# A change to a kernel

A Trainium2 kernel in Tile for eight cores. Each change is traced through the code before it is run; then its result is given, and at the end why.

## The inputs

From the reference program:

~~~python
D_MODEL = 1024
BATCH = 1
SEQ = 1024
DEPTH = 1
CHUNK = 64
N_MEM = 256
EPS = 1e-6
GLA_HEADS = 4
GLA_DK = 64
GLA_DV = 128
GLA_WIDTH = GLA_HEADS * GLA_DV
GLA_KW = GLA_HEADS * GLA_DK
GATE_RANK = 16
GATE_TAU = 16.0
SG_WIDTH = D_MODEL - GLA_WIDTH
SG_GROUPS = 4
SG_GROUP_CH = SG_WIDTH // SG_GROUPS
SG_BLOCK = 128
X_HEADS = 4
X_HEAD_DIM = D_MODEL // X_HEADS
D_FF = -(-8 * D_MODEL // (3 * 256)) * 256
OFF_Q = 0
OFF_K = OFF_Q + GLA_KW
OFF_V = OFF_K + GLA_KW
OFF_G = OFF_V + GLA_WIDTH
OFF_A = OFF_G + GLA_WIDTH
OFF_U = OFF_A + GATE_RANK
OFF_SV = OFF_U + SG_WIDTH
D_IN = OFF_SV + SG_WIDTH
kernel_name = "hybrid_gla_gmlp_memxattn_sandwich"
_drawn_inputs = setup_float32
def setup_float32(seed: int = 0) -> dict:
    key = jax.random.key(0)
    ks = jax.random.split(key, 24)
    L = DEPTH
    def w(k, shape, fan_in):
        return jax.random.normal(k, shape, jnp.float32) * (fan_in ** -0.5)
    def gain(k, shape):
        return 1.0 + 0.02 * jax.random.normal(k, shape, jnp.float32)
    def small(k, shape):
        return 0.02 * jax.random.normal(k, shape, jnp.float32)
    return {
        "x": jax.random.normal(ks[0], (BATCH, SEQ, D_MODEL), jnp.float32),
        "mem": jax.random.normal(ks[1], (BATCH, N_MEM, D_MODEL), jnp.float32),
        "norm_mix_pre": gain(ks[2], (L, D_MODEL)),
        "w_in": w(ks[3], (L, D_MODEL, D_IN), D_MODEL),
        "w_gate_up": w(ks[4], (L, GATE_RANK, GLA_KW), GATE_RANK),
        "b_gate": 0.5 + 0.1 * jax.random.normal(ks[5], (L, GLA_KW), jnp.float32),
        "gla_onorm": gain(ks[6], (L, GLA_WIDTH)),
        "sg_ln_g": gain(ks[7], (L, SG_WIDTH)),
        "sg_ln_b": small(ks[8], (L, SG_WIDTH)),
        "w_spatial": 0.5 * w(ks[9], (L, SG_GROUPS, SG_BLOCK, SG_BLOCK), SG_BLOCK),
        "b_spatial": gain(ks[10], (L, SG_GROUPS, SG_BLOCK)),
        "w_out": w(ks[11], (L, GLA_WIDTH + SG_WIDTH, D_MODEL), GLA_WIDTH + SG_WIDTH),
        "norm_mix_post": gain(ks[12], (L, D_MODEL)),
        "norm_x_pre": gain(ks[13], (L, D_MODEL)),
        "norm_mem": gain(ks[14], (L, D_MODEL)),
        "w_xq": w(ks[15], (L, D_MODEL, D_MODEL), D_MODEL),
        "w_xkv": w(ks[16], (L, D_MODEL, 2 * D_MODEL), D_MODEL),
        "w_xo": w(ks[17], (L, D_MODEL, D_MODEL), D_MODEL),
        "norm_x_post": gain(ks[18], (L, D_MODEL)),
        "norm_ffn_pre": gain(ks[19], (L, D_MODEL)),
        "w_ffn_gu": w(ks[20], (L, D_MODEL, 2 * D_FF), D_MODEL),
        "w_ffn_down": w(ks[21], (L, D_FF, D_MODEL), D_FF),
        "norm_ffn_post": gain(ks[22], (L, D_MODEL)),
    }
def setup_float32(seed=0):
    import zlib
    import numpy as np
    out = dict(_drawn_inputs(seed))
    spreads = {}
    factors = {'gla_onorm': 5.458,
     'sg_ln_g': 8.0,
     'sg_ln_b': 8.0,
     'b_spatial': 5.197,
     'norm_mix_post': 3.613,
     'norm_x_pre': 4.205,
     'norm_mem': 2.992,
     'norm_x_post': 13.821,
     'norm_ffn_pre': 11.247,
     'norm_ffn_post': 22.961}
    for name, (base, spread) in spreads.items():
        noise = np.random.default_rng([zlib.crc32(name.encode()), seed]).standard_normal(out[name].shape)
        drawn = base * np.exp(spread * noise) if base else spread * noise
        out[name] = __import__('jax').numpy.asarray(drawn.astype(out[name].dtype))
    for name, factor in factors.items():
        out[name] = (out[name] * factor).astype(out[name].dtype)
    return out
def setup_inputs():
    return {k: jnp.asarray(v).astype(jnp.bfloat16) for k, v in setup_float32(0).items()}
~~~

## The kernel

This version passes the check below. Lines that stand in the diff are not repeated here, as marked.

~~~python
# ... lines 1 to 6 stand in the diff
AF = mybir.ActivationFunctionType
ALU = mybir.AluOpType
AX = mybir.AxisListType
ET = mybir.EngineType
# ... lines 11 to 23 stand in the diff
    t = np.arange(128)
# ... lines 25 to 39 stand in the diff
            rk[r, :, j] = 1.0 if (7 - j) < r else 0.0
        d = np.ones(8)
        d[0] = 0
        rk[r, :, 8:16] = d
        rk[r, :, 16:24] = d
        rk[r, :, 24] = 1.0 if r < 4 else 0.0
        rk[r, :, 25] = 1.0 if r >= 4 else 0.0
    return cf, cb, rk
def kernel(tc, ins, outs):
    nc = tc.nc
    cf_np, cb_np, rk_np = _tables()
    cf_d = nc.inline_tensor(cf_np, name="cf_tab")
# ... lines 52 to 63 stand in the diff
        if tag is None:
            return sb.tile(shape, dt, name=name)
        return sb.tile(shape, dt, name=name, tag=tag, bufs=bufs)
    def PS(name="ps"):
        return pp.tile([128, 512], F32, tag="ps", name=name, bufs=5)
    def PT(name="pt", dt=F16):
        return pp.tile([128, 8, 128], dt, tag="pt", name=name, bufs=2)
    def ld(dst, src):
        i = nc.sync.dma_start(out=dst, in_=src)
        if hold[0] is not None:
            tc.add_manual_dep(i.ins, hold[0].ins.name, DEP, reason="pace")
            hold[0] = None
        return i
    def ldg(dst, src):
        return nc.gpsimd.dma_start(out=dst, in_=src)
    V, A, G, P = nc.vector, nc.scalar, nc.gpsimd, nc.tensor
    zt = T([128, 512], BF, "zt")
    V.memset(zt[:], 0.0)
    idle = pp.tile([128, 512], F32, tag="idle", name="idle", bufs=1)
    def warm(n):
        for _ in range(n):
            P.matmul(idle[:], zt[:, 0:128], zt[:], start=True, stop=True)
    st8 = T([128, 8, 260], F16, "st8")
    kv8 = T([128, 8, 512], F16, "kv8")
    cm1 = tc.collective(replica_groups=GROUPS, shared_outs=[st8[:], kv8[:]], sems=2)
    c1 = cm1.__enter__()
# ... lines 90 to 97 stand in the diff
    ld(idh[:], ch_d[:, :])
# ... lines 99 to 131 stand in the diff
    V.memset(B[:], 0.0)
    junk = T([128, 1024], BF, "junk")
    A.preload_act_table_set("natural_log_exp_and_others")
    epst = T([128, 2], F32, "epst")
    V.memset(epst[:, 0:1], EPS)
    V.memset(epst[:, 1:2], 256.0 * EPS)
    def rstd(ss, name, scale, eps, w=1, on_pool=True):
        m = T([128, w], F32, name + "_m")
        (G if on_pool else V).tensor_scalar(m[:], ss, scale, eps, ALU.mult, ALU.add)
        r = T([128, w], F32, name + "_r")
        G.tensor_tensor(r[:], m[:], mhalf[:, 0:w], op=ALU.pow)
        return r
    def rstd_a(ss, name, scale, bias, w=1, shift=0.0):
        m = T([128, w], F32, name + "_m")
        A.activation(m[:], ss, AF.Ln, bias=bias, scale=scale)
        r = T([128, w], F32, name + "_r")
        A.activation(r[:], m[:], AF.Exp, bias=shift, scale=-0.5)
        return r
    ssx = T([128, 1], F32, "ssx")
    A.activation(junk[:], x_t[:], AF.Square, accum_out=ssx[:])
    rx = rstd_a(ssx[:], "x", 1.0 / 1024, epst[:, 0:1])
    xn = T([128, 1024], F16, "xn", "t1", 1)
    V.tensor_scalar_mul(xn[:], x_t[:], rx[:])
    gcol0 = T([128, 8], F32, "gcol0")
    gps0 = PT("gps0", BF)
    warm(4)
    P.transpose(gps0[:, 0, 0:8], r0[:], ident[0:8, 0:8])
    warm(4)
    A.activation(gcol0[:], gps0[:, 0, 0:8], AF.Copy)
    gcol = T([128, 32], F32, "gcol")
    def bc(g, n, w=128):
        return g.unsqueeze(2).to_broadcast([128, n, w])
    def transpose_scaled(src, gap, dst, name, split=2):
        n = 8 // split
        for hh in range(split):
            p = PT(name)
            for k in range(n):
                kk = hh * n + k
                P.transpose(p[:, k, :], src[:, kk * 128:kk * 128 + 128], idh[:])
            V.tensor_tensor(dst[:, hh * n:hh * n + n, :], p[:, 0:n, :], bc(gap[:, hh * n:hh * n + n], n), op=ALU.mult)
    xT = T([128, 8, 128], F16, "xT", "xT", 3)
    transpose_scaled(xn, gcol0, xT, "xTp")
    warm(2)
    pa = PS("pa")
    for k in range(8):
        P.matmul(pa[0:16, 0:128], w_a[:, k, 0:16], xT[:, k, :], start=(k == 0), stop=(k == 7))
    alrT = T([16, 128], F16, "alrT")
    V.tensor_copy(alrT[:], pa[0:16, 0:128])
    warm(2)
    pz = PS("pz")
    P.matmul(pz[:, 0:256], alrT[:], w_gup[:], start=True, stop=True)
    pk = PS("pk")
    for k in range(8):
        P.matmul(pk[:, 0:256], xT[:, k, :], w_k[:, k, :], start=(k == 0), stop=(k == 7))
    z = T([128, 256], F32, "z")
    V.tensor_tensor(z[:], pz[:, 0:256], bgate[:], op=ALU.add)
    az = T([128, 256], F32, "az")
    A.activation(az[:], z[:], AF.Abs)
    ez = T([128, 256], F32, "ez")
    A.activation(ez[:], az[:], AF.Exp, scale=-1.0)
    lz = T([128, 256], F32, "lz")
    A.activation(lz[:], ez[:], AF.Ln, bias=1.0)
    la = T([128, 256], F32, "la")
    V.scalar_tensor_tensor(la[:], z[:], 0.0, lz[:], ALU.min, ALU.subtract)
    pv = PS("pv")
    for k in range(2):
        P.matmul(pv[:, :], xT[:, k, :], w_v[:, k, :], start=(k == 0), stop=False)
    pd = PS("pd")
    P.matmul(pd[:, 0:256], mdec, la[:], start=True, stop=True)
    for p in range(2):
        P.matmul(pd[:, 256 + 2 * p:258 + 2 * p], la[:, 128 * p:128 * p + 128], cind, start=True, stop=True)
    dec = T([128, 256], F32, "dec")
    A.activation(dec[:], pd[:, 0:256], AF.Exp, scale=1.0 / 16)
    kd = T([128, 256], F16, "kd")
    V.tensor_tensor(kd[:], pk[:, 0:256], dec[:], op=ALU.mult)
    ac = T([128, 2, 2], F32, "ac")
    A.activation(ac[:].rearrange("p a b -> p (a b)"), pd[:, 256:260], AF.Exp, scale=1.0 / 16)
    st = T([128, 260], F16, "st")
    lat = T([128, 2, 2], F32, "lat")
    V.tensor_copy(lat[:].rearrange("p a b -> p (a b)"), pd[:, 256:260])
    lt = T([128, 2], F32, "lt")
    V.tensor_tensor(lt[:], lat[:, :, 0], lat[:, :, 1], op=ALU.add)
    V.tensor_copy(st[:, 256:258], lt[:])
    V.tensor_tensor(st[:, 258:260], lt[:], st[:, 256:258], op=ALU.subtract)
    atot = T([128, 2], F32, "atot")
    A.activation(atot[:], lt[:], AF.Exp, scale=1.0 / 16)
    for k in range(2, 8):
        P.matmul(pv[:, :], xT[:, k, :], w_v[:, k, :], start=False, stop=(k == 7))
    v = T([128, 512], F16, "v")
    A.activation(v[:, 0:256], pv[:, 0:256], AF.Copy)
    V.tensor_copy(v[:, 256:512], pv[:, 256:512])
    pu = [PS("pu0"), PS("pu1")]
    for c in range(2):
        for h in range(4):
            p, hh = h // 2, h % 2
            P.matmul(pu[c][64 * hh:64 * hh + 64, 128 * p:128 * p + 128],
                     kd[64 * c:64 * c + 64, 64 * h:64 * h + 64],
                     v[64 * c:64 * c + 64, 128 * h:128 * h + 128], start=True, stop=True)
    u0 = T([128, 256], F32, "u0")
    A.activation(u0[:], pu[0][:, 0:256], AF.Copy)
    for p in range(2):
        s = slice(128 * p, 128 * p + 128)
        last = V.scalar_tensor_tensor(st[:, s], u0[:, s], ac[:, p, 1:2], pu[1][:, s], ALU.mult, ALU.add)
    inc = c1.remote_dma_broadcast_einops(st8[:], st[:], remote_sem=c1.sems[0], repeat="R p f -> S p R f")
    c1.wait_inc(c1.sems[0], inc, acquire=[st8[:]])
    def bload(nm, n):
        t = T([128, n], BF, "b_" + nm)
        ld(t[:], ins[nm][0].partition_broadcast(128))
# ... lines 240 to 267 stand in the diff
    scl = T([128, 1], F32, "scl")
    V.reciprocal(scl[:], isc[:])
    isc2 = T([128, 1], F32, "isc2")
    V.scalar_tensor_tensor(isc2[:], isc[:], 1.0 / 1024, isc[:], ALU.mult, ALU.mult)
    xs = T([128, 1024], F16, "xs")
    V.tensor_scalar_mul(xs[:], x_t[:], scl[:])
    lnisc = T([128, 1], F32, "lnisc")
    A.activation(lnisc[:], isc[:], AF.Ln)
    lnscl = T([128, 1], F32, "lnscl")
    V.tensor_scalar_mul(lnscl[:], lnisc[:], -1.0)
    lnisc16 = T([128, 1], F32, "lnisc16")
    V.tensor_scalar_add(lnisc16[:], lnisc[:], -float(np.log(16.0)))
    gps = PT("gps", BF)
    P.transpose(gps[:, 0, 0:32], rows[:], ident[0:32, 0:32])
    V.tensor_copy(gcol[:], gps[:, 0, 0:32])
    gm = T([128, 2, 8], F32, "gm")
    for i in range(2):
        G.tensor_scalar_mul(gm[:, i], gcol[:, 8:16], rk[:, 24 + i:25 + i])
    pq = PS("pq")
    for p in range(2):
        for k in range(8):
            P.matmul(pq[:, 128 * p:128 * p + 128], w_q[:, k, 128 * p:128 * p + 128], xT[:, k, :], start=(k == 0), stop=(k == 7))
    qT = T([128, 2, 128], F16, "qT")
    V.tensor_copy(qT[:].rearrange("p a b -> p (a b)"), pq[:, 0:256])
    pg = PS("pg")
    for k in range(8):
        P.matmul(pg[:], xT[:, k, :], w_g[:, k, :], start=(k == 0), stop=(k == 7))
    psv = PS("psv")
    for k in range(8):
        P.matmul(psv[:], xT[:, k, :], w_sv[:, k, :], start=(k == 0), stop=(k == 7))
    lav = T([128, 8, 2], F32, "lav")
    V.tensor_tensor(lav[:], st8[:, :, 256:258], st8[:, :, 258:260], op=ALU.add)
    for p in range(2):
        V.tensor_tensor(B[:, p, 1:8], lav[:, 7:0:-1, p], rk[:, 0:7], op=ALU.mult)
    E = T([128, 16], F32, "E")
    V.tensor_tensor_scan(E[:], rk[:, 8:24], B[:].rearrange("p a b -> p (a b)"), 0.0, ALU.mult, ALU.add)
    W = T([128, 2, 8], F32, "W")
    A.activation(W[:].rearrange("p a b -> p (a b)"), E[:], AF.Exp, scale=1.0 / 16)
    A.preload_act_table_set("gelu_apprx_tanh_and_others")
    for p in range(2):
        V.tensor_tensor(W[:, p, :], W[:, p, :], rk[:, 0:8], op=ALU.mult)
    us = T([128, 7, 256], F16, "us", "m4", 3)
    psin = PS("psin")
    for j in (4, 0, 1, 5, 2, 3, 6):
        for p in range(2):
            s = slice(128 * p, 128 * p + 128)
            (G if j in (4, 5, 6) and p else V).tensor_scalar_mul(us[:, j, s], st8[:, j, s], W[:, p, 7 - j:8 - j])
    for i, j in enumerate((0, 1, 4, 2, 3, 5, 6)):
        P.matmul(psin[:, 0:256], idh[:], us[:, j, :], start=(i == 0), stop=(i == 6))
    S = [T([128, 256], F16, "S0"), T([128, 256], F16, "S1")]
    for c in range(2):
        for p in range(2):
            s = slice(128 * p, 128 * p + 128)
            V.scalar_tensor_tensor(S[c][:, s], psin[:, s], ac[:, p, 0:1] if c == 0 else atot[:, p:p + 1],
                                   u0[:, s] if c == 0 else st[:, s], ALU.mult, ALU.add)
    mix = T([128, 1024], F16, "mix")
    sv = T([128, 512], F32, "sv")
    A.activation(sv[:], psv[:], AF.Gelu_apprx_tanh)
    th = T([128, 512], F16, "th")
    A.activation(th[:], pg[:], AF.Tanh, scale=0.5)
    pu2 = PS("pu2")
    for k in range(8):
        P.matmul(pu2[:, 0:240], xT[:, k, :], w_a[:, k, 16:256], start=(k == 0), stop=(k == 7))
    for k in range(8):
        P.matmul(pu2[:, 240:512], xT[:, k, :], w_u1[:, k, :], start=(k == 0), stop=(k == 7))
    po = [PS("po0"), PS("po1")]
    for c in range(2):
        for h in range(4):
            p, hh = h // 2, h % 2
            P.matmul(po[hh][64 * c:64 * c + 64, 128 * p:128 * p + 128],
                     qT[64 * hh:64 * hh + 64, p, 64 * c:64 * c + 64],
                     S[c][64 * hh:64 * hh + 64, 128 * p:128 * p + 128], start=True, stop=True)
    sso = T([128, 4], F32, "sso")
    for h in range(4):
        p, hh = h // 2, h % 2
        A.activation(junk[:, 0:128], po[hh][:, 128 * p:128 * p + 128], AF.Square, accum_out=sso[:, h:h + 1])
    ug = T([128, 512], F16, "ug")
    A.activation(ug[:], pu2[:], AF.Gelu_apprx_tanh)
    A.preload_act_table_set("natural_log_exp_and_others")
    bs = T([128, 6], F32, "bs")
    V.bn_stats(bs[:], sv[:])
    ba = T([128, 2], F32, "ba")
    V.bn_aggr(ba[:], bs[:])
    rsv = rstd(ba[:, 1:2], "sv", 1.0, EPS)
    ro = rstd(sso[:], "o", 256.0 / (64.0 * 128.0), 256.0 * EPS, w=4)
    gs = T([128, 512], F16, "gs")
    V.scalar_tensor_tensor(gs[:], th[:], 1.0, pg[:], ALU.add, ALU.mult)
    pw = PT("pw", BF)
    for g in range(4):
        P.transpose(pw[:, g, :], ws[:, g, :], ident)
    wsT = T([128, 4, 128], BF, "wsT")
    V.tensor_copy(wsT[:], pw[:, 0:4, :])
    V.memset(wsT[64:128, :, 0:64], 0.0)
    svn = T([128, 512], F16, "svn")
    V.tensor_scalar(svn[:], sv[:], ba[:, 0:1], rsv[:], ALU.subtract, ALU.mult)
    V.tensor_mul(svn[:], svn[:], lng[:])
    V.tensor_add(svn[:], svn[:], lnb[:])
    pzz = PS("pzz")
    for g in range(4):
        P.matmul(pzz[:, 128 * g:128 * g + 128], wsT[:, g, :], svn[:, 128 * g:128 * g + 128], start=True, stop=True)
    ssm = T([128, 2], F32, "ssm")
    memn = T([128, 2, 1024], F16, "memn", "m4", 3)
    memT = T([128, 8, 256], F16, "memT", "m4", 3)
    for t in range(2):
        A.activation(junk[:], mem[:, t, :], AF.Square, accum_out=ssm[:, t:t + 1])
    rm = rstd_a(ssm[:], "mem", 1.0 / 1024, epst[:, 0:1], w=2)
    wkg = T([128, 2, 8, 256], F16, "wkg")
    for i in range(2):
        G.tensor_tensor(wkg[:, i], w_kv[:], bc(gm[:, i], 8, 256), op=ALU.mult)
    for h in range(4):
        p, hh = h // 2, h % 2
        V.scalar_tensor_tensor(mix[:, 128 * h:128 * h + 128], po[hh][:, 128 * p:128 * p + 128], ro[:, h:h + 1],
                               gs[:, 128 * h:128 * h + 128], ALU.mult, ALU.mult)
    for g in range(4):
        s = slice(128 * g, 128 * g + 128)
        V.scalar_tensor_tensor(mix[:, 512 + 128 * g:640 + 128 * g], pzz[:, s], gcol[:, 28 + g:29 + g], ug[:, s], ALU.add, ALU.mult)
    for t in range(2):
        V.tensor_scalar_mul(memn[:, t, :], mem[:, t, :], rm[:, t:t + 1])
    mixT = T([128, 8, 128], F16, "mixT", "xT", 3)
    pm2 = PT("pm2")
    for k in range(4):
        P.transpose(pm2[:, k, :], mix[:, 128 * k:128 * k + 128], idh[:])
    V.tensor_tensor(mixT[:, 0:4, :], pm2[:, 0:4, :], bc(gcol[:, 24:28], 4), op=ALU.mult)
    pm = PT("pm")
# ... lines 392 to 402 stand in the diff
            for k in range(8):
                P.matmul(ps[n][:], lhs[:, k, :], w[n][:, k, :], start=(k == 0), stop=(k == 7))
        return ps
    def diag(name, s1, s2=None):
        d = T([128, 128], F16, name)
        if s2 is None:
            V.tensor_scalar_mul(d[:], idh[:], s1)
        else:
            V.tensor_scalar(d[:], idh[:], s1, s2, ALU.mult, ALU.mult)
        return d
    def post_head(ps, gb, name, other=None):
        ss2 = T([128, 2], F32, name + "_ss2")
        t1 = T([128, 1024], F16, name + "_t1", "t1", 1)
        b0 = T([128, 1], F32, name + "_b0")
        for n in range(2):
            s = slice(512 * n, 512 * n + 512)
            A.activation(junk[:, s], ps[n][:], AF.Square, accum_out=ss2[:, n:n + 1])
            if n == 0:
                G.tensor_scalar(b0[:], ss2[:, 0:1], 1.0 / 1024, EPS, ALU.mult, ALU.add)
            V.tensor_mul(t1[:, s], ps[n][:], gb[:, s])
        rsc = rstd_a(ss2[:, 1:2], name, 1.0 / 1024, b0[:], shift=lnscl[:])
        return t1, ss2, rsc
    def mm_T(dst, terms, gap, name):
        for hh in range(2):
            p = PS(name)
            for k in range(4):
                kk = hh * 4 + k
                for i, (src, d) in enumerate(terms):
# ... lines 431 to 436 stand in the diff
            P.matmul(pka[:, 256 * t:256 * t + 256], wkg[:, 0, k, 128 * t:128 * t + 128], memT[:, k, :], start=(k == 0), stop=False)
        for k in range(8):
            P.matmul(pka[:, 256 * t:256 * t + 256], memT[:, k, 128 * t:128 * t + 128], wkg[:, 1, k, :], start=False, stop=(k == 7))
    t1, _, rsc = post_head(pj, gpm, "x1")
    d1 = diag("d1", rsc[:])
    x1T = T([128, 8, 128], F16, "x1T", "xT", 3)
    mm_T(x1T, [(xs, idh[:]), (t1, d1[:])], gcol[:, 0:8], "x1Tp")
    kv = T([128, 512], F16, "kv")
    lastkv = A.activation(kv[:], pka[:], AF.Copy)
    inc = c1.remote_dma_broadcast_einops(kv8[:], kv[:], remote_sem=c1.sems[1], repeat="R p f -> S p R f")
# ... lines 447 to 464 stand in the diff
        V.scalar_tensor_tensor(ys[:, s], t1[:, s], rsc[:], xs[:, s], ALU.mult, ALU.add)
    sy = T([128, 1], F32, "sy")
    A.activation(junk[:], ys[:], AF.Square, accum_out=sy[:])
    s16 = rstd_a(sy[:], "x1y", isc2[:], epst[:, 0:1], shift=lnisc16[:])
    ns16 = T([128, 1], F32, "ns16")
    V.tensor_scalar_mul(ns16[:], s16[:], -1.0)
    xqT = T([128, 8, 128], F16, "xqT")
    pxq = [PS("pxq0"), PS("pxq1")]
    pscs = []
    def xq(hb, js):
        for j in js:
            for k in range(8):
                P.matmul(pxq[hb][:, 128 * j:128 * j + 128], w_xq[hb][:, k, 128 * j:128 * j + 128], x1T[:, k, :], start=(k == 0), stop=(k == 7))
        if js[-1] == 3:
            A.activation(xqT[:, 4 * hb:4 * hb + 4, :], pxq[hb][:].rearrange("p (a b) -> p a b", b=128), AF.Copy)
    mx = T([128, 4], F32, "mx")
    nm = T([128, 4], F32, "nm")
    sm = T([128, 4], F32, "sm")
    pe = T([128, 4, 256], F16, "pe")
    def scores(b):
        p = PS("psc")
        for i in range(2):
            h = 2 * b + i
            for d in range(2):
                P.matmul(p[:, 256 * i:256 * i + 256], xqT[:, 2 * h + d, :], kv8[:, h, 256 * d:256 * d + 256], start=(d == 0), stop=(d == 1))
        V.reduce_max(mx[:, 2 * b:2 * b + 2], p[:].rearrange("p (h m) -> p h m", h=2), axis=AX.X)
        V.tensor_scalar_mul(nm[:, 2 * b:2 * b + 2], mx[:, 2 * b:2 * b + 2], ns16[:])
        for i in range(2):
            h = 2 * b + i
            A.activation(pe[:, h, :], p[:, 256 * i:256 * i + 256], AF.Exp, bias=nm[:, h:h + 1], scale=s16[:], accum_out=sm[:, h:h + 1])
    oT = T([128, 8, 128], F16, "oT", "xT", 3)
    rs = T([128, 4], F32, "rs")
    pn = T([128, 4, 256], F16, "pn")
    pT = T([128, 4, 2, 128], F16, "pT")
    ppts = {}
    def norm_p(h):
        V.reciprocal(rs[:, h:h + 1], sm[:, h:h + 1])
        V.tensor_scalar_mul(pn[:, h, :], pe[:, h, :], rs[:, h:h + 1])
        ppts[h] = PT("ppT")
        for t in range(2):
            P.transpose(ppts[h][:, t, :], pn[:, h, 128 * t:128 * t + 128], idh[:])
    def pv_(h):
        if h < 2:
            V.tensor_copy(pT[:, h], ppts[h][:, 0:2, :])
        else:
            A.activation(pT[:, h], ppts[h][:, 0:2, :], AF.Copy)
        warm(1)
        pot = PS("pot")
        for d in range(2):
            for t in range(2):
                P.matmul(pot[:, 128 * d:128 * d + 128], kv8[:, 4 + h, 256 * t + 128 * d:256 * t + 128 * d + 128], pT[:, h, t, :], start=(t == 0), stop=(t == 1))
        if h % 2:
            A.activation(oT[:, 2 * h:2 * h + 2, :], pot[:, 0:256].rearrange("p (a b) -> p a b", b=128), AF.Copy)
        else:
            V.tensor_copy(oT[:, 2 * h:2 * h + 2, :], pot[:, 0:256].rearrange("p (a b) -> p a b", b=128))
    xq(0, (0, 1, 2, 3))
    xq(1, (0, 1))
    scores(0)
    xq(1, (2, 3))
    norm_p(0)
    norm_p(1)
    scores(1)
    pv_(0)
    warm(2)
    norm_p(2)
    pv_(1)
    norm_p(3)
    pv_(2)
    pv_(3)
    pj = proj(oT, w_xo)
    ss2 = T([128, 2], F32, "x2_ss2")
    stt = T([128, 2], F32, "x2_stt")
    sxt = T([128, 2], F32, "x2_sxt")
    t2 = T([128, 1024], F16, "t2", "t1", 1)
    b0 = T([128, 1], F32, "x2_b0")
    for n in range(2):
        s = slice(512 * n, 512 * n + 512)
        A.activation(junk[:, s], pj[n][:], AF.Square, accum_out=ss2[:, n:n + 1])
        if n == 0:
            G.tensor_scalar(b0[:], ss2[:, 0:1], 1.0 / 1024, EPS, ALU.mult, ALU.add)
        V.tensor_mul(t2[:, s], pj[n][:], gpx[:, s])
        V.scalar_tensor_tensor(mix[:, s], t2[:, s], 2.0, ys[:, s], ALU.mult, ALU.mult, accum_out=sxt[:, n:n + 1])
        if n == 1:
            rsc2 = rstd_a(ss2[:, 1:2], "x2", 1.0 / 1024, b0[:], shift=lnscl[:])
        A.activation(junk[:, s], t2[:, s], AF.Square, accum_out=stt[:, n:n + 1])
    sq2 = T([128, 2], F32, "x2_sq")
    V.scalar_tensor_tensor(sq2[:, 0:1], stt[:, 0:1], rsc2[:], sxt[:, 0:1], ALU.mult, ALU.add)
    V.scalar_tensor_tensor(sq2[:, 0:1], sq2[:, 0:1], rsc2[:], sy[:], ALU.mult, ALU.add)
    V.scalar_tensor_tensor(sq2[:, 1:2], stt[:, 1:2], rsc2[:], sxt[:, 1:2], ALU.mult, ALU.add)
# ... lines 554 to 656 stand in the diff
~~~

## The check

Each version is built for the chip and then run in the instruction-level simulator with its race detector on. The run must end, and the outputs must be finite and agree with the reference within bounds. A version can fail by a data race, a semaphore race, a deadlock, NaN or inf, wrong values, a read of memory that it has not written, or a refusal by the build. The simulator fills memory that was never written with NaN and refuses most reads of bytes that still belong to an earlier tile. Tile gives a tile its slot at its first write; tiles of one tag take their slots in the order in which the code first writes them, while other ready work may be reordered; a deadlock over slots is found when the kernel is built.

## Change 1, to the kernel above

~~~diff
--- before.py
+++ after.py
@@ -1,6 +1,8 @@
 import numpy as np
 import concourse.bass as bass
 from concourse import mybir
+from concourse.libnrt import PhysicalAddress
+from concourse.replica_groups import get_dma_mask_from_physical, logical_to_physical_core_id
 BF = mybir.dt.bfloat16
 F32 = mybir.dt.float32
 F16 = mybir.dt.float16
@@ -11,13 +13,12 @@
 ALL8 = ("core_a", "core_b", "hbm")
 GROUPS = [list(range(8))]
 EPS = 1e-6
-NP = 4
-TP = 128 // NP
-H = TP // 2
+FJ = 11
+FF = FJ * 128
 def input_shard_spec():
     return {
         "x": (None, ALL8, None),
-        "w_ffn_down": (None, ALL8, None),
+        "w_ffn_down": (None, "hbm", None),
         "w_xkv": (None, None, ALL8),
     }
 def _tables():
@@ -25,15 +26,9 @@
     same = (t[:, None] // 64) == (t[None, :] // 64)
     mdec = (same & (t[:, None] > t[None, :])).astype(np.float32)
     ind = (t[:, None] // 64 == np.arange(2)[None, :]).astype(np.float32)
-    blk = ((t[:, None] % TP) == (t[None, :] % TP)).astype(np.float32)
-    cf = np.concatenate([mdec, ind, blk], axis=1)
+    cf = np.concatenate([mdec, ind], axis=1)
     ident = np.eye(128, dtype=np.float32)
-    sel = np.zeros((128, 2 * TP), np.float32)
-    for tt in range(2):
-        for r in range(8):
-            for p in range(H):
-                sel[r * H + p, tt * TP + tt * H + p] = 1.0
-    cb = np.concatenate([ident, sel], axis=1)
+    cb = ident
     rk = np.zeros((8, 128, 26), np.float32)
     for r in range(8):
         for j in range(8):
@@ -52,12 +47,12 @@
     cb_d = nc.inline_tensor(cb_np.astype(mybir.dt.np(BF)), name="cb_tab")
     ch_d = nc.inline_tensor(np.eye(128, dtype=np.float16), name="ch_tab")
     rk_d = nc.inline_tensor(rk_np, name="rk_tab")
-    x2_d = nc.dram_tensor("x2_bounce", [128, 1024], BF)
     pid = nc.sync.partition_id()
+    half = pid % 2
     with tc.sbuf_pool(name="sb", bufs=1) as sb, tc.psum_pool(name="pp", bufs=1) as pp:
         with tc.manual_schedule(engines={ET.PE, ET.Activation, ET.DVE, ET.SP, ET.Pool}):
-            _body(tc, nc, ins, outs[0], sb, pp, pid, cf_d, cb_d, ch_d, rk_d, x2_d)
-def _body(tc, nc, ins, out, sb, pp, pid, cf_d, cb_d, ch_d, rk_d, x2_d):
+            _body(tc, nc, ins, outs[0], sb, pp, pid, half, cf_d, cb_d, ch_d, rk_d)
+def _body(tc, nc, ins, out, sb, pp, pid, half, cf_d, cb_d, ch_d, rk_d):
     DEP = mybir.DependencyInfo(mybir.DependencyClass.Sync, mybir.DependencyReason.DATA)
     hold = [None]
     def T(shape, dt, name, tag=None, bufs=1):
@@ -90,8 +85,8 @@
     x_t = T([128, 1024], BF, "x_t")
     idh = T([128, 128], F16, "idh")
     r0 = T([8, 128], BF, "r0")
-    cb = T([128, 128 + 2 * TP], BF, "cb")
-    cf = T([128, 258], F32, "cf")
+    cb = T([128, 128], BF, "cb")
+    cf = T([128, 130], F32, "cf")
     rk = T([128, 26], F32, "rk")
     rows = T([32, 128], BF, "rows")
     ld(x_t[:], ins["x"][0])
@@ -99,33 +94,32 @@
     ld(r0[:], ins["norm_mix_pre"][0].rearrange("(a b) -> a b", b=128))
     ld(cb[:], cb_d[:, :])
     winv = ins["w_in"][0].rearrange("(kt p) c -> p kt c", p=128)
-    def wload(name, c0, c1_):
-        w = c1_ - c0
-        tag, bufs = {256: ("s4", 4), 512: ("w8", 3)}.get(w, (None, 1))
-        t = T([128, 8, w], BF, name, tag, bufs)
-        ld(t[:], winv[:, :, c0:c1_])
+    A0 = T([128, 2, 8, 512], BF, "A0", "A0", 1)
+    A1 = T([128, 8192], BF, "A1", "A1", 1)
+    A2 = T([128, 6144], BF, "A2", "A2", 1)
+    def wload(t, c0, c1_):
+        ld(t, winv[:, :, c0:c1_])
         return t
-    w_a = wload("w_a", 1536, 1792)
+    def part(t, o, w):
+        return t[:, o:o + 8 * w].rearrange("p (k c) -> p k c", k=8)
+    w_a = wload(part(A2, 0, 256), 1536, 1792)
     w_gup = T([16, 256], BF, "w_gup")
     ld(w_gup[:], ins["w_gate_up"][0])
     bgate = T([128, 256], BF, "bgate")
     ld(bgate[:], ins["b_gate"][0].partition_broadcast(128))
     ld(cf[:], cf_d[:, :])
-    w_k = wload("w_k", 256, 512)
-    w_v = wload("w_v", 512, 1024)
+    w_k = wload(part(A1, 0, 256), 256, 512)
+    w_v = wload(A0[:, 0], 512, 1024)
     for i, (nm, n) in enumerate((("norm_x_pre", 8), ("norm_mem", 8), ("norm_ffn_pre", 8), ("gla_onorm", 4))):
         ld(rows[8 * i:8 * i + n, :], ins[nm][0].rearrange("(a b) -> a b", b=128))
     ld(rows[28:32, :], ins["b_spatial"][0])
     ld(rk[:], rk_d[bass.ds(pid, 1), :, :].rearrange("o p f -> (o p) f"))
-    w_q = wload("w_q", 0, 256)
-    w_g = wload("w_g", 1024, 1536)
-    w_sv = wload("w_sv", 2064, 2576)
+    w_q = wload(part(A1, 2048, 256), 0, 256)
+    w_g = wload(A0[:, 1], 1024, 1536)
+    w_sv = wload(part(A1, 4096, 512), 2064, 2576)
     ident = cb[:, 0:128]
-    def sel(t):
-        return cb[:, 128 + TP * t:128 + TP * t + TP]
     mdec = cf[:, 0:128]
     cind = cf[:, 128:130]
-    blk = cf[:, 130:258]
     mhalf = T([128, 4], F32, "mhalf")
     V.memset(mhalf[:], -0.5)
     B = T([128, 2, 8], F32, "B")
@@ -240,28 +234,31 @@
         return t
     def big(name, src, tag=None, bufs=1):
         vv = src.rearrange("(kt p) c -> p kt c", p=128)
-        ts = []
+        t = T([128, 2, 8, 512], BF, name, tag, bufs)
         for j in range(2):
-            t = T([128, 8, 512], BF, f"{name}{j}", tag, bufs)
-            ld(t[:], vv[:, :, j * 512:(j + 1) * 512])
-            ts.append(t)
-        return ts
+            ld(t[:, j], vv[:, :, j * 512:(j + 1) * 512])
+        return [t[:, 0], t[:, 1]]
     hold[0] = last
-    w_u1 = wload("w_u1", 1792, 2064)
+    w_u1 = wload(part(A2, 2048, 272), 1792, 2064)
     ws = T([128, 4, 128], BF, "ws")
     ld(ws[:], ins["w_spatial"][0].rearrange("g i j -> i g j"))
     lng = bload("sg_ln_g", 512)
     lnb = bload("sg_ln_b", 512)
     mem = T([128, 2, 1024], BF, "mem", "m4", 3)
     ld(mem[:], ins["mem"][0].rearrange("(t p) d -> p t d", p=128))
-    w_kv = T([128, 8, 256], BF, "w_kv", "s4", 4)
+    w_kv = T([128, 8, 256], BF, "w_kv")
     ld(w_kv[:], ins["w_xkv"][0].rearrange("(kt p) c -> p kt c", p=128))
-    w_o = big("w_o", ins["w_out"][0], "wo", 2)
+    w_o = big("w_o", ins["w_out"][0], "wo", 1)
     gpm = bload("norm_mix_post", 1024)
-    xqv = ins["w_xq"][0].rearrange("(kt p) c -> p kt c", p=128)
-    w_xq = [T([128, 8, 512], BF, "w_xq0"), T([128, 8, 512], BF, "w_xq1")]
-    ld(w_xq[0][:], xqv[:, :, 0:512])
-    ld(w_xq[1][:], xqv[:, :, 512:1024])
+    w_xq = big("w_xq", ins["w_xq"][0], "xq", 1)
+    guv = ins["w_ffn_gu"][0].rearrange("(kt p) (s c) -> p kt s c", p=128, s=2)
+    w_gu = []
+    def guload(c, s):
+        w = 512 if c < 2 else 384
+        if s == 0:
+            w_gu.append(T([128, 2, 8, w], BF, f"w_gu{c}", f"A{c}", 1))
+        ld(w_gu[c][:, s], guv[:, :, s, bass.ds(half * FF + 512 * c, w)])
+    guload(0, 0)
     isc = T([128, 1], F32, "isc")
     V.reciprocal(isc[:], rx[:])
     V.tensor_scalar_add(isc[:], isc[:], 1.0)
@@ -392,11 +389,6 @@
     for k in range(4, 8):
         P.transpose(pm[:, k, :], mix[:, 128 * k:128 * k + 128], idh[:])
     A.activation(mixT[:, 4:8, :], pm[:, 4:8, :], AF.Copy)
-    for t in range(2):
-        p = PT("memp")
-        for k in range(8):
-            P.transpose(p[:, k, :], memn[:, t, 128 * k:128 * k + 128], idh[:])
-        A.activation(memT[:, :, 128 * t:128 * t + 128], p[:], AF.Copy)
     def proj(lhs, w):
         ps = [PS("pj0"), PS("pj1")]
         for n in range(2):
@@ -431,6 +423,11 @@
                     P.matmul(p[:, 128 * k:128 * k + 128], src[:, kk * 128:kk * 128 + 128], d, start=(i == 0), stop=(i == len(terms) - 1))
             V.tensor_tensor(dst[:, hh * 4:hh * 4 + 4, :], p[:].rearrange("p (a b) -> p a b", b=128), bc(gap[:, hh * 4:hh * 4 + 4], 4), op=ALU.mult)
     pj = proj(mixT, w_o)
+    for t in range(2):
+        p = PT("memp")
+        for k in range(8):
+            P.transpose(p[:, k, :], memn[:, t, 128 * k:128 * k + 128], idh[:])
+        A.activation(memT[:, :, 128 * t:128 * t + 128], p[:], AF.Copy)
     pka = PS("pka")
     for t in range(2):
         for k in range(8):
@@ -447,18 +444,13 @@
     c1.wait_inc(c1.sems[1], inc, acquire=[kv8[:]])
     cm1.__exit__(None, None, None)
     hold[0] = lastkv
-    w_xo = big("w_xo", ins["w_xo"][0], "w8", 3)
+    w_xo = big("w_xo", ins["w_xo"][0], "wo", 1)
     gpx = bload("norm_x_post", 1024)
-    guv = ins["w_ffn_gu"][0].rearrange("(kt p) (s c) -> p kt s c", p=128, s=2)
-    w_gu = T([128, 8, 2, 352], BF, "w_gu")
-    for s in range(2):
-        ld(w_gu[:, :, s, :], guv[:, :, s, bass.ds(pid * 352, 352)])
-    w_dn = T([128, 3, 1024], BF, "w_dn")
-    ld(w_dn[:, 0:2, :], ins["w_ffn_down"][0][0:256, :].rearrange("(kt p) c -> p kt c", p=128))
-    ld(w_dn[0:96, 2, :], ins["w_ffn_down"][0][256:352, :])
-    gpf = T([128, 256], BF, "gpf")
-    for c in range(4):
-        ld(gpf[32 * c:32 * c + 32, :], ins["norm_ffn_post"][0][256 * c:256 * c + 256].partition_broadcast(32))
+    guload(0, 1)
+    for c in (1, 2):
+        for g in range(2):
+            guload(c, g)
+    gpf = bload("norm_ffn_post", 1024)
     ys = T([128, 1024], F16, "ys")
     for n in range(2):
         s = slice(512 * n, 512 * n + 512)
@@ -554,103 +546,100 @@
     V.scalar_tensor_tensor(sq2[:, 1:2], sq2[:, 1:2], rsc2[:], sq2[:, 0:1], ALU.mult, ALU.add)
     q2 = rstd_a(sq2[:, 1:2], "x2y", isc2[:], epst[:, 0:1], shift=lnisc[:])
     A.preload_act_table_set("silu_and_others")
-    ag = [T([128, 8, 8 * TP], F16, f"ag{q}", "s4", 4) for q in range(NP)]
-    rv = [T([128, 4, 1024], BF, f"rv{i}", "wo", 2) for i in range(2)]
-    xa = T([128, 2, 8, 256], BF, "x38a", "w8", 3)
-    xb = [T([128, 8, 256], BF, f"x38b{i}", "m4", 3) for i in range(2)]
-    x38 = [xa[:, 0], xa[:, 1], xb[0][:], xb[1][:]]
-    cm2 = tc.collective(replica_groups=GROUPS, shared_outs=[a[:] for a in ag] + [r[:] for r in rv] + [xa[:], xb[0][:], xb[1][:]], sems=16)
+    xp = T([128, 8, 128], F16, "xp")
+    rv = T([128, 1024], BF, "rv", "m4", 3)
+    x38 = T([128, 7, 1024], BF, "x38", "xq", 1)
+    cm2 = tc.collective(replica_groups=GROUPS, shared_outs=[xp[:], rv[:], x38[:]], sems=3)
     c2 = cm2.__enter__()
+    def target(arm, rank):
+        lg = arm.logical - arm.logical % 8 + rank
+        ph = logical_to_physical_core_id(lg, arm.node_id_4)
+        pa = PhysicalAddress.from_phys(ph, node_id=arm.node_id_4)
+        return dict(pid=pa.pnc, routing_id=pa.rid, dma_engine_mask=get_dma_mask_from_physical(arm.pa.phys, ph))
+    def engines_in(arm, q):
+        lg = arm.logical - arm.logical % 8
+        a, b = (logical_to_physical_core_id(lg + i, arm.node_id_4) for i in (q, 0))
+        return get_dma_mask_from_physical(a, b).bit_count()
+    def swap(dst, src, sem):
+        for arm in tc.SwitchCoreId([ET.Pool], n=512):
+            to = target(arm, (arm.logical % 8) ^ 1)
+            c2.remote_dma(dst, src, remote_sem=sem, **to)
+            c2.wait_inc(sem, to["dma_engine_mask"].bit_count(), acquire=[dst])
     da = diag("da", q2[:])
     db = diag("db", rsc2[:], q2[:])
-    x2T = T([128, NP, 8, TP], F16, "x2T", "xT", 3)
-    pts = []
-    for hh in range(2):
-        p = PS("x2Tp")
-        for k in range(4):
-            kk = hh * 4 + k
-            P.matmul(p[:, 128 * k:128 * k + 128], ys[:, kk * 128:kk * 128 + 128], da[:], start=True, stop=False)
-            P.matmul(p[:, 128 * k:128 * k + 128], t2[:, kk * 128:kk * 128 + 128], db[:], start=False, stop=True)
-        pts.append(p[:].rearrange("p (a b) -> p a b", b=128))
-    for q in range(NP):
-        for hh in range(2):
-            V.tensor_tensor(x2T[:, q, hh * 4:hh * 4 + 4, :], pts[hh][:, :, TP * q:TP * q + TP],
-                            bc(gcol[:, 16 + hh * 4:20 + hh * 4], 4, TP), op=ALU.mult)
-        inc = c2.remote_dma_broadcast_einops(ag[q][:], x2T[:, q].rearrange("p a b -> p (a b)"), remote_sem=c2.sems[q], repeat="R p f -> S p R f")
-        c2.wait_inc(c2.sems[q], inc, acquire=[ag[q][:]])
+    x2T = T([128, 8, 128], F16, "x2T", "xT", 3)
+    mm_T(x2T, [(ys, da[:]), (t2, db[:])], gcol[:, 16:24], "x2Tp")
+    swap(xp[:].rearrange("p a b -> p (a b)"), x2T[:].rearrange("p a b -> p (a b)"), c2.sems[0])
+    hO = T([128, FJ, 128], BF, "hO")
+    hQ = T([128, FJ, 128], BF, "hQ")
+    def gu(src, dst, j0, nj):
+        pgu = PS("pgu")
+        w = 128 * nj
+        for s in range(2):
+            for j in range(j0, j0 + nj):
+                c, o = j // 4, 128 * (j % 4)
+                a = w * s + 128 * (j - j0)
+                for k in range(8):
+                    P.matmul(pgu[:, a:a + 128], w_gu[c][:, s, k, o:o + 128], src[:, k, :], start=(k == 0), stop=(k == 7))
+        sg = T([128, 256], BF, "sg", "sg", 3)
+        i = A.activation(sg[:, 0:w], pgu[:, 0:w], AF.Silu)
+        V.tensor_mul(dst[:, j0:j0 + nj, :].rearrange("p a b -> p (a b)"), sg[:, 0:w], pgu[:, w:2 * w])
+        return i
+    hold[0] = gu(x2T, hO, 0, 2)
+    w_dn = T([128, FJ, 1024], BF, "w_dn")
+    for a, b in ((0, 4), (4, 8), (8, 11)):
+        ld(w_dn[:, a:b, :], ins["w_ffn_down"][0][128 * a:128 * b, :].rearrange("(kt p) c -> p kt c", p=128))
+    gu(x2T, hO, 2, 2)
     x2 = T([128, 1024], BF, "x2")
     x2s = T([128, 1024], F16, "x2s", "x2s", 1)
     V.scalar_tensor_tensor(x2s[:], t2[:], rsc2[:], ys[:], ALU.mult, ALU.add)
     V.tensor_scalar_mul(x2[:], x2s[:], isc[:])
-    x2c = T([128, NP, 256], BF, "x2c")
-    ld(x2_d[:, :], x2[:])
-    for c in range(4):
-        ld(x2c[TP * c:TP * c + TP, :, :], x2_d[:, 256 * c:256 * c + 256].rearrange("(q t) f -> t q f", q=NP))
-    ms = (128, 128, 96)
-    hhs = {}
-    def gu(q, j):
-        if j == 0:
-            hhs[q] = T([128, 3, 2, 8, H], BF, f"hh{q}", "hh", 2)
-        agv = ag[q][:].rearrange("p r (k t) -> p k r t", k=8)
-        M = ms[j]
-        pgu = PS("pgu")
-        for s in range(2):
-            for k in range(8):
-                P.matmul(pgu[0:M, 256 * s:256 * s + 256], w_gu[:, k, s, 128 * j:128 * j + M], agv[:, k], start=(k == 0), stop=(k == 7))
-        sg = T([128, 256], BF, "sg", "sg", 3)
-        A.activation(sg[0:M], pgu[0:M, 0:256], AF.Silu)
-        V.tensor_mul(hhs[q][0:M, j].rearrange("p t r h -> p r t h"),
-                     sg[0:M].rearrange("p (r t h) -> p r t h", r=8, t=2),
-                     pgu[0:M, 256:512].rearrange("p (r t h) -> p r t h", r=8, t=2))
-    def rvt(q, t):
-        return rv[q // 2][:, 2 * (q % 2) + t, :]
-    def down(q):
-        for t in range(2):
-            fp = T([128, 1024], BF, f"fp{q}_{t}", "fp", 4)
-            for n in range(2):
-                pf = PS("pf")
-                for j in range(3):
-                    M = ms[j]
-                    P.matmul(pf[:], hhs[q][0:M, j, t].rearrange("p r h -> p (r h)"), w_dn[0:M, j, 512 * n:512 * n + 512], start=(j == 0), stop=(j == 2))
-                if n == 0:
-                    A.activation(fp[:, 0:512], pf[:], AF.Copy)
-                else:
-                    V.tensor_copy(fp[:, 512:1024], pf[:])
-            sm_ = c2.sems[4 + 2 * q + t]
-            inc = c2.remote_dma_broadcast_einops(rvt(q, t), fp[:], remote_sem=sm_, rearrange="R (S p) f -> S (R p) f")
-            c2.wait_inc(sm_, inc, acquire=[rvt(q, t)])
-    def reduce(q):
-        pr = PS("pr")
-        for c in range(4):
-            for t in range(2):
-                P.matmul(pr[TP * c:TP * c + TP, 0:256], sel(t), rvt(q, t)[:, 256 * c:256 * c + 256], start=(t == 0), stop=(t == 1))
-        ssf = T([128, 1], F32, f"ssf{q}")
-        A.activation(junk[:, 0:256], pr[:, 0:256], AF.Square, accum_out=ssf[:])
-        t1 = T([128, 256], BF, f"t1f{q}")
-        V.tensor_mul(t1[:], pr[:, 0:256], gpf[:])
-        return ssf, t1
-    def final(q, ssf, t1):
-        pss = PS("pss")
-        P.matmul(pss[:, 0:1], blk, ssf[:], start=True, stop=True)
-        rf = rstd(pss[:, 0:1], f"f{q}", 1.0 / 1024, EPS, on_pool=False)
-        x3 = T([128, 256], BF, f"x3{q}")
-        V.scalar_tensor_tensor(x3[:], t1[:], rf[:], x2c[:, q, :], ALU.mult, ALU.add)
-        inc = c2.remote_dma_broadcast_einops(x38[q], x3[:], remote_sem=c2.sems[12 + q], repeat="R p f -> S p R f")
-        c2.wait_inc(c2.sems[12 + q], inc, acquire=[x38[q]])
-        ov = out[0].rearrange("(r q t) (c f) -> q c t r f", r=8, q=NP, c=4)
-        for c in range(4):
-            ld(ov[q, c], x38[q][TP * c:TP * c + TP, :, :])
-    for j in range(3):
-        gu(0, j)
-    for q in range(NP):
-        if q + 1 < NP:
-            gu(q + 1, 0)
-        down(q)
-        if q + 1 < NP:
-            gu(q + 1, 1)
-            a = reduce(q)
-            gu(q + 1, 2)
-            final(q, *a)
+    for j in (0, 2, 4, 6, 8):
+        gu(xp, hQ, j, 2)
+    gu(xp, hQ, 10, 1)
+    gu(x2T, hO, 4, 2)
+    fp = T([128, 1024], BF, "fp", "m4", 3)
+    for n in range(2):
+        pf = PS("pf")
+        for j in range(FJ):
+            P.matmul(pf[:], hQ[:, j, :], w_dn[:, j, 512 * n:512 * n + 512], start=(j == 0), stop=(j == FJ - 1))
+        if n == 0:
+            A.activation(fp[:, 0:512], pf[:], AF.Copy)
         else:
-            final(q, *reduce(q))
+            V.tensor_copy(fp[:, 512:1024], pf[:])
+    swap(rv[:], fp[:], c2.sems[1])
+    gu(x2T, hO, 6, 2)
+    gu(x2T, hO, 8, 2)
+    gu(x2T, hO, 10, 1)
+    ssf = T([128, 2], F32, "ssf")
+    t3 = T([128, 1024], BF, "t3", "m4", 3)
+    pf = [PS("pf0"), PS("pf1")]
+    for n in range(2):
+        s = slice(512 * n, 512 * n + 512)
+        P.matmul(pf[n][:], ident, rv[:, s], start=True, stop=False)
+        for j in range(FJ):
+            P.matmul(pf[n][:], hO[:, j, :], w_dn[:, j, s], start=False, stop=(j == FJ - 1))
+        A.activation(junk[:, s], pf[n][:], AF.Square, accum_out=ssf[:, n:n + 1])
+        if n == 0:
+            bf_ = T([128, 1], F32, "bf")
+            G.tensor_scalar(bf_[:], ssf[:, 0:1], 1.0 / 1024, EPS, ALU.mult, ALU.add)
+        V.tensor_mul(t3[:, s], pf[n][:], gpf[:, s])
+    mf = T([128, 1], F32, "mf")
+    V.scalar_tensor_tensor(mf[:], ssf[:, 1:2], 1.0 / 1024, bf_[:], ALU.mult, ALU.add)
+    rf = T([128, 1], F32, "rf")
+    G.tensor_tensor(rf[:], mf[:], mhalf[:, 0:1], op=ALU.pow)
+    x3 = T([128, 1024], BF, "x3", "t1", 1)
+    for n in range(2):
+        s = slice(512 * n, 512 * n + 512)
+        V.scalar_tensor_tensor(x3[:, s], t3[:, s], rf[:], x2[:, s], ALU.mult, ALU.add)
+    for arm in tc.SwitchCoreId([ET.Pool], n=512):
+        r = arm.logical % 8
+        if r:
+            c2.remote_dma(x38[:, r - 1, :], x3[:], remote_sem=c2.sems[2], **target(arm, 0))
+        else:
+            c2.wait_inc(c2.sems[2], sum(engines_in(arm, q) for q in range(1, 8)), acquire=[x38[:]])
+    ld(out[0][0:128, :], x3[:])
+    ov = out[0][128:1024, :].rearrange("(r p) f -> p r f", p=128)
+    for a, b in ((0, 3), (3, 7)):
+        ld(ov[:, a:b], x38[:, a:b, :])
     cm2.__exit__(None, None, None)
~~~

### Trace

1. Hunks in order.
   - Imports: address helpers added.
   - Constants: FJ = 11, FF = 1408; `w_ffn_down` is sharded over "hbm" only.
   - Tables: `sel` and `blk` removed; `cb` is [128,128], `cf` is [128,130].
   - `x2_d` bounce removed; `half = pid % 2` added.
   - Loads: the `w_*` tiles become parts of A0, A1, A2. `big` makes one tile; tags "wo" and "xq" have one slot each. `guload` reuses A0, A1, A2.
   - The memT transposes move after `pj = proj(mixT, w_o)`.
   - Late loads: w_xo in "wo", gpf [128,1024].
   - Tail: all-core gather replaced by a pair swap (xp, rv) and a gather into x38 (tag "xq"), with three semaphores.

2. Do the parts of A1 and A2 overlap? A1: w_k 0–2048, w_q 2048–4096, w_sv 4096–8192. A2: w_a 0–2048, and w_u1 from 2048 to 2048 + 8·272 = 4224, under 6144. `w_gu` needs 2·8·512 = 8192 elements for c = 0, 1 and 2·8·384 = 6144 for c = 2, which are the sizes of A0, A1, A2. All disjoint and fitting.

3. `guload(0, 0)` is written before the pg matmuls that still read A0 as w_g. Can it lock up? It waits on SP for the last reader of A0. The SP loads ahead of it include w_u1, held on `last`, which precedes those matmuls. w_v and w_g were loaded earlier. PE reaches pg without any SP load behind `guload(0, 0)`, so there is no cycle. w_xo in "wo" waits for the `proj(mixT, w_o)` readers, and its loads w_o and gpm are ahead of it. A1 and A2 are refilled after psv and pu2. No cycle appears here either.

4. Space, in bytes per partition. A0 + A1 + A2 = 45056; wo 16384; xq 16384; w_dn 11·1024·2 = 22528; m4 3·4096 = 12288; xT 6144; st8 4160; kv8 8192; wkg 8192; w_kv 4096; hO + hQ 5632; sg 1536. These come to 150592. The 2048-byte tiles x_t, junk, gpm, xs, mix, sv, t1, gpx, gpf, ys, xqT, pe, pn, pT, xp, x2, x2s give 34816: 185408. The 1024-byte ones zt, z, az, ez, lz, la, dec, v, u0, ws, lng, lnb, th, ug, gs, wsT, svn, kv, with the S pair, give 19456: 204864. idh, r0, cb, rows, alrT, d1, da, db give 2048; w_gup, bgate, kd, qT give 2048; cf and st give 1040: 210000. Small statistics and tables add just under 1000, so about 210980. Padding each to 32 bytes adds about 1300: roughly 212260 against 208 KiB = 212992. It fits, by well under 1 KiB. The Trainium skill's SBUF page gives 208 KiB only as approximate, so a little risk remains.

5. m4 has three slots: mem, us, memn, memT, rv, fp, t3 in that order. memT takes a slot after mem or us ends; mem ends with the memn writes and us with psin. rv stays live until the two identity matmuls, fp until its send ends, and t3 takes the third slot, whose earlier tiles are finished. x3 in "t1" follows t2, whose last reader is x2s. x2s comes before x3 on the same DVE. That holds.

6. Do the FFN numbers add up? `guv` column `half * FF + 512 * c`, c = 2, covers 1024–1408 of 1408. j = 10 uses c = 2, o = 256, ending at 384. The shard of w_ffn_down is 1408 rows = 11·128; the earlier `pid * 352` slices with "hbm" last in ALL8 make hbm the low bit of pid, so `half` matches. hQ is the partner's tokens through this half, sent back as fp; rv arrives as the missing half and enters by `P.matmul(pf[n][:], ident, rv[:, s], start=True, stop=False)`. Sums are complete.

7. PSUM groups in `gu`: each 128-column group runs k = 0..7 to the end before the next starts in that bank. A later start clears written-bits but not data, as the Trainium skill's PSUM page says, so finished sums survive. j = 10: w = 128, columns 0–128 and 128–256. In `pf`, each bank has one open group. rv and ident are both BF.

8. Swap: each core sends on Pool to rank ^ 1, then waits on its own copy of sems[0], or sems[1] for rv. Both sides send before waiting, so no cycle. The expected number is the bit count of the outgoing mask, while the increments come from the partner's mask. Whether these counts agree depends on `get_dma_mask_from_physical`, not printed. Each of `sems[0]` and `sems[1]` has one use and one sender, the partner, so different increments cannot meet one wait.

9. New legality: Pool reads only SBUF (`ssf`, `mf`, `mhalf`); `mf` is on DVE with SBUF inputs; `t3` has one PSUM input. Legal.

10. Who writes x38 before the last stores? For r = 1..7 the arm runs `c2.remote_dma(x38[:, r - 1, :], x3[:], ..., **target(arm, 0))`: slots 0..6, all on core 0. Core 0 alone runs `c2.wait_inc(c2.sems[2], ..., acquire=[x38[:]])`. Core 1 writes slot 0 of core 0's x38; core 4 slot 3; core 7 slot 6. On core 0 all seven slots are filled and waited for.

11. And on core 4? After the switch come `ld(out[0][0:128, :], x3[:])` and, for (0,3) and (3,7), `ld(ov[:, a:b], x38[:, a:b, :])`, outside any condition on r. Nothing has targeted core 4's x38: every send names rank 0, and no local engine writes it. Its tag is "xq", whose slot held w_xq, 16384 bytes; x38 covers the first 14336. So cores 1–7 read bytes last written as another tile's data, without a write or an acquire under the name x38. The old code sent x38 to every core. Declaring x38 in `shared_outs` writes nothing. If those cores' outputs were ignored and the read tolerated, the run would still succeed; no printed line shows either.

12. Weighing: space fits narrowly, the slots free in order, and the sums are complete. The standing fault is step 11: a store on seven cores reading x38 that never arrived there, on every schedule. A refusal of that read would come before any comparison of values; wrong output on those cores is next. The unseen treatment of non-root cores keeps a substantial chance of a pass. The forecast is a read of memory still holding another tile's data.

Verdict before the run: it reads memory that it has not written, or goes out of bounds (chance of passing: 45 in 100).

### Result

The version read memory that it had not written, or went out of bounds.

~~~text
concourse.bass_interp.WorkerFailure: Worker process crashed during simulation: 3 (exit code 1), 4 (exit code 1), 7 (exit code 1)
Worker 3 raised RuntimeError: Attempt to read data for sbuf tensor x38_826 (id: 131) accessed memory that's potentially conflicting with
- w_xq_285 (line 61, id: 54)
(The other workers' errors are in this exception's `raised`, and on stderr.)
~~~

## Trying a fix

Step 11 found this fault: workers 3, 4 and 7 read `x38_826` where `w_xq_285` held tag "xq", because `target(arm, 0)` fills x38 on core 0 only. Every core runs the stores, so every core needs all eight blocks; skipping stores would leave outputs incomplete.

~~~diff
--- before.py
+++ after.py
@@ -549,5 +549,5 @@
     xp = T([128, 8, 128], F16, "xp")
     rv = T([128, 1024], BF, "rv", "m4", 3)
-    x38 = T([128, 7, 1024], BF, "x38", "xq", 1)
+    x38 = T([128, 8, 1024], BF, "x38", "xq", 1)
     cm2 = tc.collective(replica_groups=GROUPS, shared_outs=[xp[:], rv[:], x38[:]], sems=3)
     c2 = cm2.__enter__()
@@ -633,13 +633,8 @@
         s = slice(512 * n, 512 * n + 512)
         V.scalar_tensor_tensor(x3[:, s], t3[:, s], rf[:], x2[:, s], ALU.mult, ALU.add)
-    for arm in tc.SwitchCoreId([ET.Pool], n=512):
-        r = arm.logical % 8
-        if r:
-            c2.remote_dma(x38[:, r - 1, :], x3[:], remote_sem=c2.sems[2], **target(arm, 0))
-        else:
-            c2.wait_inc(c2.sems[2], sum(engines_in(arm, q) for q in range(1, 8)), acquire=[x38[:]])
-    ld(out[0][0:128, :], x3[:])
-    ov = out[0][128:1024, :].rearrange("(r p) f -> p r f", p=128)
-    for a, b in ((0, 3), (3, 7)):
+    inc = c2.remote_dma_broadcast_einops(x38[:], x3[:], remote_sem=c2.sems[2], repeat="R p f -> S p R f")
+    c2.wait_inc(c2.sems[2], inc, acquire=[x38[:]])
+    ov = out[0].rearrange("(r p) f -> p r f", p=128)
+    for a, b in ((0, 4), (4, 8)):
         ld(ov[:, a:b], x38[:, a:b, :])
     cm2.__exit__(None, None, None)
~~~

Each sender now fills its own one of eight slots on every core, and the stores wait for the returned count. The tile grows to 16384 bytes, exactly the size of w_xq in the same slot, so space is unchanged. The broadcast form matches kv8, with the whole output stored from rows ordered by rank. The remaining risk is mixing the pair sends and a broadcast in one collective, or wrong values that the crash hid. Chance of passing: 82 in 100.

The patched version passed the check.

The run confirms that with the broadcast all eight cores have a writer for every block of `x38` they store; the patched version was not run on a chip. The patch cures the fault but gives up the gather to core 0 alone and the direct store of `x3`. "so every core needs all eight blocks" is unproven: the change may have meant core 0's output alone to count, and no run tried the stores there only. `engines_in` is left unused.

## Why change 1 failed

The rule comes from the check: most reads of bytes of an earlier tile are refused before the new tile is written. `shared_outs` and `c2.wait_inc` write nothing; a wait only declares a count, and the join after the arms pads the other cores, where no data arrives. Before the change, a broadcast filled `x38` on every core.

A chip would likely store finite stale weights from cores 1 to 7; if those cores' outputs are ignored, only the checker objects. On those cores `ld(out[0][0:128, :], x3[:])` also puts the core's own block where core 0's belongs. It was not run there.

The trace in hindsight. The forecast was right, and step 11 decided it. Its 16384 and 14336 bytes recount correctly; so does step 4's 210000.

Step 8 is false in "then waits on its own copy" as something that follows the send on Pool: by default `c2.wait_inc` executes nothing and holds no engine; later users of the acquired buffer wait. Its conclusion of no cycle stands.

Step 5's slot order "rv, fp, t3" is a guess: `rv` is first filled by the swap, printed after the writes of `fp`, and whether `shared_outs` counts as a write is not printed. Step 6's reading of "hbm" as the low bit and step 8's mask counts rest on unprinted code too.

The result settles step 4's doubt: the build found space. The patched version keeps the pair swaps with their masks, and the shards, and passed.

To carry over. When an all-core gather becomes a gather to one core, check that every read of the destination tile that the other cores run still has a writer there, above all when the tile reuses another tile's slot.
